# A change to a kernel

A Trainium2 kernel in Tile for eight cores. Each change is traced through the code before it is run; then its result is given, and at the end why.

## The inputs

From the reference program:

~~~python
D_MODEL = 1024
BATCH = 1
SEQ = 512
DEPTH = 2
GRID_W = 64
CTX_LEN = 256
Q_BLOCK = 128
ROPE_THETA = 10000.0
EPS = 1e-6
N_MOD = 6
N_BRANCH = 3
CONV_DIM = 512
CONV_WIDTH = 31
MLA_HEADS = 8
MLA_Q_RANK = 384
MLA_KV_RANK = 256
MLA_NOPE = 64
MLA_ROPE = 32
MLA_V = 64
MLA_QK = MLA_NOPE + MLA_ROPE
GQA_HEADS = 8
GQA_KV_HEADS = 2
GQA_HEAD_DIM = 64
GQA_GROUP = GQA_HEADS // GQA_KV_HEADS
D_FF = 2816
FFN_CONV_WIDTH = 3
MLA_SCALE = MLA_QK ** -0.5
GQA_SCALE = GQA_HEAD_DIM ** -0.5
SECTION_WIDTHS = (2 * CONV_DIM, MLA_Q_RANK, MLA_KV_RANK, MLA_ROPE,
                  GQA_HEADS * GQA_HEAD_DIM, GQA_KV_HEADS * GQA_HEAD_DIM, GQA_KV_HEADS * GQA_HEAD_DIM,
                  N_BRANCH * D_MODEL)
IN_COLS = 2 * CONV_DIM + MLA_Q_RANK + MLA_KV_RANK + MLA_ROPE + (GQA_HEADS + 2 * GQA_KV_HEADS) * GQA_HEAD_DIM + N_BRANCH * D_MODEL
kernel_name = 'hybrid_conv_mla_gqa_dit_trunk'
~~~

The reference program's inputs, by name, type and shape, before any split over the cores:

~~~text
x: bfloat16 [1, 512, 1024]
c: bfloat16 [1, 1024]
ctx: bfloat16 [1, 256, 1024]
c_ctx: bfloat16 [1024]
w_mod: bfloat16 [2, 1024, 6144]
b_mod: bfloat16 [2, 6144]
g_norm1: bfloat16 [2, 1024]
g_norm2: bfloat16 [2, 1024]
w_in: bfloat16 [2, 1024, 5536]
b_gate: bfloat16 [2, 3072]
conv_dw_w: bfloat16 [2, 31, 512]
conv_dw_b: bfloat16 [2, 512]
conv_ln_g: bfloat16 [2, 512]
conv_ln_b: bfloat16 [2, 512]
w_conv_out: bfloat16 [2, 512, 1024]
g_q_a: bfloat16 [2, 384]
w_q_b: bfloat16 [2, 384, 768]
g_kv_a: bfloat16 [2, 256]
w_kv_b: bfloat16 [2, 256, 1024]
g_mla_q: bfloat16 [2, 96]
g_mla_k: bfloat16 [2, 96]
w_mla_o: bfloat16 [2, 512, 1024]
g_gqa_q: bfloat16 [2, 64]
g_gqa_k: bfloat16 [2, 64]
w_gqa_o: bfloat16 [2, 512, 1024]
w_out: bfloat16 [2, 1024, 1024]
w_up: bfloat16 [2, 1024, 5632]
ffn_dw_w: bfloat16 [2, 3, 5632]
ffn_dw_b: bfloat16 [2, 5632]
w_down: bfloat16 [2, 2816, 1024]
~~~

## The kernel

This version passes the check below. Parts that the changes do not touch are left out, as marked.

~~~python
import ml_dtypes
import numpy as np
import concourse.bass as bass
from concourse import mybir
AF = mybir.ActivationFunctionType
ALU = mybir.AluOpType
AX = mybir.AxisListType
BF = mybir.dt.bfloat16
F32 = mybir.dt.float32
F16 = mybir.dt.float16
FR = mybir.dt.float32r
EIGHT = ("core_a", "core_b", "hbm")
EPS = 1e-6
FB = (128, 128, 96)
def input_shard_spec():
    last3 = (None, None, EIGHT)
    last2 = (None, EIGHT)
    return {
        "x": last3, "ctx": last3,
        "g_norm1": last2, "g_norm2": last2,
        "conv_dw_w": last3, "conv_dw_b": last2, "conv_ln_g": last2, "conv_ln_b": last2,
        "w_conv_out": last3,
        "w_mla_o": last3, "w_gqa_o": last3, "w_out": last3,
        "w_down": (None, EIGHT, None),
    }
def rope_tables(rot, rows, cols):
    nf = rot // 4
    inv = 1.0 / (10000.0 ** (np.arange(nf, dtype=np.float32) / nf))
    ar, ac = rows[:, None] * inv, cols[:, None] * inv
    ang = np.concatenate([ar, ar, ac, ac], axis=-1)
    return np.cos(ang).T, np.sin(ang).T
def build_consts():
    eye = np.eye(128, dtype=np.float32)
    sel = np.zeros((128, 2), np.float32)
    sel[0:64, 0] = 1.0
    sel[64:128, 1] = 1.0
    rows = np.repeat(np.arange(8), 64).astype(np.float32)
    cols = np.tile(np.arange(64), 8).astype(np.float32)
    own = np.zeros((8, 96, 192), np.float32)
    own[:, :32, 0:32] = 1.0
    own[:, :32, 64:128] = 1.0
    for rot, c0 in ((32, 0), (64, 64)):
        c, s = (a.T for a in rope_tables(rot, rows, cols))
        s = s.reshape(512, 2, 2, rot // 4) * np.array([-1.0, 1.0], np.float32)[None, None, :, None]
        for h in range(2):
            own[:, 32 + 32 * h:64 + 32 * h, c0:c0 + rot] = c.reshape(2, 8, 32, rot)[h]
            own[:, 32 + 32 * h:64 + 32 * h, c0 + rot:c0 + 2 * rot] = s.reshape(2, 8, 32, rot)[h]
    return (np.concatenate([eye, sel], 1).astype(ml_dtypes.bfloat16), eye, own)
class Stream:
    def __init__(self, i):
        self.i, self.name = i, "cab"[i]
        self.cond = 1 if i == 0 else 0
        self.sl = slice(256 * i, 256 * i + 256)
class Wide:
    def __init__(self, name, a, e):
        self.name, self.n, self.sl = name, e - a, slice(a, e)
        self.o = 0 if name == "c" else 2
        self.nb, self.nh = self.n // 128, self.n // 2
def kernel(tc, ins, outs):
    from contextlib import ExitStack
    with ExitStack() as es:
        K(tc, ins, outs, es).run()
class K:
    def __init__(self, tc, ins, outs, es):
        self.tc, self.nc, self.ins, self.outs = tc, tc.nc, ins, outs
        self.const = es.enter_context(tc.sbuf_pool(name="const", bufs=1))
        self.wp = es.enter_context(tc.sbuf_pool(name="wts", bufs=1))
        self.ex = es.enter_context(tc.sbuf_pool(name="exch", bufs=1))
        self.wk = es.enter_context(tc.sbuf_pool(name="work", bufs=1))
        self.wk2 = es.enter_context(tc.sbuf_pool(name="work2", bufs=2))
        self.wkb = es.enter_context(tc.sbuf_pool(name="workb", bufs=14))
        self.wkf = es.enter_context(tc.sbuf_pool(name="workf", bufs=8))
        self.pb = es.enter_context(tc.psum_pool(name="pbig", bufs=8))
        self.S = [Stream(i) for i in range(3)]
        self.C, self.X = Wide("c", 0, 256), Wide("x", 256, 768)
        self.es = es
        self.nsem = 0
        self.dsts = {}
        self.view = {}
    def big(self, dtype=F32):
        return self.pb.tile([128, 512], F32, name="big", tag="big")
    def small(self, dtype=F32, cols=512):
        return self.pb.tile([128, cols], dtype, name="sml", tag="big")
    def dst(self, name, shape, dtype=F16):
        if name not in self.dsts:
            self.dsts[name] = self.ex.tile(shape, dtype, name=name)
        return self.dsts[name]
    def gather(self, out, in_, pat, rearr=False, sizes=None):
        cc = self.cc
        sem = cc.sems[self.nsem]
        self.nsem += 1
        kw = {"rearrange": pat, "sizes": sizes} if rearr else {"repeat": pat}
        inc = cc.remote_dma_broadcast_einops(out, in_, remote_sem=sem, **kw)
        cc.wait_inc(sem, inc, acquire=[out])
    def rsq(self, out, ssq, scale, n, P=128):
        nc = self.nc
        v = self.wk2.tile([128, 32], F32, name="rsqv")
        nc.vector.tensor_scalar(v[0:P, 0:n], ssq, scale, EPS, ALU.mult, ALU.add)
        nc.gpsimd.tensor_tensor(out, v[0:P, 0:n], self.nhalf[0:P, 0:n], ALU.pow)
    def setup(self):
        nc, ins, const = self.nc, self.ins, self.const
        self.pid = nc.sync.partition_id()
        c1n, eyen, ownn = build_consts()
        d1, de, self.do = (nc.inline_tensor(a, name=n) for a, n in ((c1n, "kc1"), (eyen, "kce"), (ownn, "kco")))
        self.wrm = const.tile([128, 512], BF, name="wrm")
        nc.gpsimd.memset(self.wrm[:], 0.0)
        self.ones32 = const.tile([128, 1], F32, name="ones32")
        nc.vector.memset(self.ones32[:], 1.0)
        self.nhalf = const.tile([128, 32], F32, name="nhalf")
        nc.vector.memset(self.nhalf[:], -0.5)
        self.ones = const.tile([128, 1], BF, name="ones")
        nc.vector.memset(self.ones[:], 1.0)
        thw = const.tile([128, 1], F32, name="thw")
        nc.scalar.activation(thw[:], self.ones32[:], AF.Tanh)
        self.c1 = const.tile([128, 130], BF, name="c1")
        nc.sync.dma_start(out=self.c1[:], in_=d1[:, :])
        self.ident = self.c1[:, 0:128]
        self.selb = self.c1[:, 128:130]
        s1 = const.tile([16, 128], BF, name="s1")
        s1b = const.tile([16, 128], BF, name="s1b")
        xin = self.wk.tile([128, 6, 128], BF, name="xin")
        nc.scalar.dma_start(out=xin[:, 0:2, :], in_=ins["ctx"][0].rearrange("(b p) c -> p b c", p=128))
        nc.scalar.dma_start(out=xin[:, 2:6, :], in_=ins["x"][0].rearrange("(b p) c -> p b c", p=128))
        nc.scalar.dma_start(out=s1[0:8, :], in_=ins["c"][0, :].rearrange("(k p) -> k p", p=128))
        nc.scalar.dma_start(out=s1[8:16, :], in_=ins["c_ctx"][:].rearrange("(k p) -> k p", p=128))
        nc.scalar.dma_start(out=s1b[12:14, :], in_=ins["g_norm1"][:, :])
        nc.scalar.dma_start(out=s1b[14:16, :], in_=ins["g_norm2"][:, :])
        self.wmod = {}
        self.load_wmod0(0, 2, "w_dn")
        nc.sync.dma_start(out=s1b[0:6, :], in_=ins["b_mod"][0, :].rearrange("(j c) -> j c", j=6)[:, bass.ds(self.pid * 128, 128)])
        nc.sync.dma_start(out=s1b[6:12, :], in_=ins["b_mod"][1, bass.ds(self.pid * 768, 768)].rearrange("(k p) -> k p", p=128))
        self.W = {}
        self.setup0()
        self.p1 = const.tile([128, 16], F32, name="p1")
        self.xT = const.tile([128, 768], F32, name="xT")
        px = self.small(BF, 1024)
        for b in range(6):
            nc.tensor.transpose(px[:, b * 128:b * 128 + 128], xin[:, b, :], self.ident)
        sq = self.wkb.tile([128, 512], BF, name="sq", tag="wb")
        sqc = self.wkb.tile([128, 512], BF, name="sq", tag="wb")
        pt = self.small(BF, 1024)
        nc.tensor.transpose(pt[:, 0:16], s1[:, :], self.ident[0:16, 0:16])
        nc.scalar.activation(sqc[:, 0:256], px[:, 0:256], AF.Square)
        nc.scalar.activation(sq[:], px[:, 256:768], AF.Square)
        pc = const.tile([128, 16], F32, name="pcond")
        nc.vector.tensor_copy(pc[:], pt[:, 0:16])
        pc = pc[:]
        th = const.tile([128, 16], F32, name="thc")
        nc.scalar.activation(th[:], pc, AF.Tanh, scale=0.5)
        self.stats("st", [(sqc, 2), (sq, 4)])
        sc = const.tile([128, 16], F32, name="scf")
        nc.vector.scalar_tensor_tensor(sc[:], th[:], 1.0, pc, ALU.add, ALU.mult)
        self.sc = const.tile([128, 8, 2, 2], BF, name="sc")
        scv = sc[:].rearrange("p (s k) -> p k s", s=2)
        nc.vector.tensor_scalar(scv, scv, 0.5, None, ALU.mult)
        nc.vector.tensor_copy(self.sc[:, :, 0, :], scv)
        nc.vector.tensor_tensor(self.sc[:, :, 1, :], scv, self.sc[:, :, 0, :], ALU.subtract)
        nc.vector.tensor_copy(self.xT[:, 0:256], px[:, 0:256])
        nc.vector.tensor_copy(self.xT[:, 256:768], px[:, 256:768])
        pt = self.small(BF, 1024)
        nc.tensor.transpose(pt[:, 0:16], s1b[:, :], self.ident[0:16, 0:16])
        nc.scalar.copy(self.p1[:], pt[:, 0:16])
    def warm(self, n):
        ps = self.big()
        r = self.wrm
        for _ in range(n):
            self.nc.tensor.matmul(ps[:, 0:512], r[:, 0:128], r[:], start=True, stop=True)
    def idents(self):
        nc, const = self.nc, self.const
        self.identr = const.tile([128, 128], FR, name="identr")
        nc.vector.tensor_copy(self.identr[:], self.ident)
        self.identh = const.tile([128, 128], F16, name="identh")
        nc.vector.tensor_copy(self.identh[:], self.ident)
    def idents2(self):
        nc, const = self.nc, self.const
        self.sel = const.tile([128, 2], F16, name="sel")
        nc.vector.tensor_copy(self.sel[:], self.c1[:, 128:130])
        self.identf = const.tile([128, 128], F32, name="identf")
        nc.vector.tensor_copy(self.identf[:], self.ident)
        self.negid = const.tile([128, 128], BF, name="negid")
        nc.gpsimd.tensor_scalar(self.negid[:], self.ident, -1.0, None, ALU.mult)
        for br, P in (("m", 97), ("g", 65)):
            nc.scalar.copy(self.dsts["qk" + br][P - 1:P, 1, :], self.ones32[P - 1:P, :].to_broadcast([1, 768]))
    def load_wmod0(self, b0, b1, tag):
        t = self.wp.tile([128, b1 - b0, 8, 128], BF, name=f"w_mod0{b0}", tag=tag)
        if b0:
            self.hold(t)
        src = self.ins["w_mod"][0].rearrange("(k p) (j c) -> p j k c", p=128, j=6)
        for j in range(b0, b1):
            self.wmod[j] = t[:, j - b0]
            self.nc.sync.dma_start(out=t[:, j - b0], in_=src[:, j, :, bass.ds(self.pid * 128, 128)])
    def load_wmod(self):
        w = self.wmod_1 = self.wp.tile([128, 8, 768], BF, name="w_mod", tag="modup")
        self.hold(w)
        src = self.ins["w_mod"][1].rearrange("(k p) c -> p k c", p=128)
        for k in range(0, 8, 2):
            self.nc.sync.dma_start(out=w[:, k:k + 2, :], in_=src[:, k:k + 2, bass.ds(self.pid * 768, 768)])
    def hold(self, tile):
        ap = tile[:]
        while len(ap.shape) > 2:
            ap = ap[:, 0]
        self.nc.gpsimd.memset(ap[0:1, 0:1], 0.0)
    def param_loads(self):
        nc, ins, const, pid = self.nc, self.ins, self.const, self.pid
        ld = nc.sync.dma_start
        self.s2 = s2 = const.tile([80, 128], BF, name="s2")
        nc.gpsimd.memset(s2[:], 0.0)
        self.s2a = const.tile([10, 128], BF, name="s2a")
        self.s3 = s3 = const.tile([32, 128], BF, name="s3")
        nc.gpsimd.memset(s3[:], 0.0)
        self.gr = gr = const.tile([1, 2, 320], BF, name="grow")
        self.own = const.tile([96, 192], F32, name="own")
        yield
        ld(out=self.own[:], in_=self.do[bass.ds(pid, 1), :, :].rearrange("a p c -> (a p) c"))
        for nm, c0, w in (("g_mla_q", 0, 96), ("g_mla_k", 96, 96), ("g_gqa_q", 192, 64), ("g_gqa_k", 256, 64)):
            yield ld(out=gr[:, :, c0:c0 + w], in_=ins[nm][:, :].unsqueeze(0))
        yield ld(out=self.s2a[0:6, :], in_=ins["g_q_a"][:, :].rearrange("l (b c) -> (l b) c", c=128))
        yield ld(out=self.s2a[6:10, :], in_=ins["g_kv_a"][:, :].rearrange("l (b c) -> (l b) c", c=128))
        for l in range(2):
            yield ld(out=s3[16 * l:16 * l + 15, :], in_=ins["conv_dw_w"][l, 0:30, :].rearrange("(p q) c -> p (q c)", q=2))
            yield ld(out=s3[16 * l + 15:16 * l + 16, 0:64], in_=ins["conv_dw_w"][l, 30:31, :])
        for i, nm in enumerate(("conv_dw_b", "conv_ln_g", "conv_ln_b")):
            yield ld(out=s2[6 + 2 * i:8 + 2 * i, 0:64], in_=ins[nm][:, :])
        yield ld(out=s2[0:6, :], in_=ins["b_gate"][:, :].rearrange("l (b c) -> (l b) c", b=3)[:, bass.ds(pid * 128, 128)])
        for i in range(3):
            off = bass.ds(pid * 352 + 128 * i, FB[i])
            yield ld(out=s2[22 + 12 * i:34 + 12 * i, 0:FB[i]], in_=ins["ffn_dw_w"][:, :, :].rearrange("l t (h c) -> (l t h) c", h=2)[:, off])
            yield ld(out=s2[58 + 4 * i:62 + 4 * i, 0:FB[i]], in_=ins["ffn_dw_b"][:, :].rearrange("l (h c) -> (l h) c", h=2)[:, off])
    def setup2(self):
        nc, const = self.nc, self.const
        pt = self.small(BF, 1024)
        nc.tensor.transpose(pt[:, 0:80], self.s2[:, :], self.ident[0:80, 0:80])
        nc.tensor.transpose(pt[:, 80:112], self.s3[:, :], self.ident[0:32, 0:32])
        self.p2 = const.tile([128, 112], F32, name="p2")
        self.p2h = const.tile([128, 112], F32, name="p2h")
        nc.scalar.copy(self.p2[:], pt[:, 0:112])
        nc.scalar.copy(self.p2[64:128, 6:12], pt[0:64, 6:12])
        nc.gpsimd.tensor_scalar(self.p2h[:], self.p2[:], 0.5, None, ALU.mult)
    def setup1(self):
        nc, const = self.nc, self.const
        pt = self.small(BF, 1024)
        nc.tensor.transpose(pt[:, 0:10], self.s2a[:, :], self.ident[0:10, 0:10])
        self.p2a = const.tile([128, 10], F32, name="p2a")
        nc.scalar.copy(self.p2a[:], pt[:, 0:10])
        self.gb = const.tile([96, 2, 320], F32, name="gb")
        on = const.tile([1, 96], BF, name="onerow")
        nc.gpsimd.memset(on[:], 1.0)
        for l in range(2):
            pg = self.small()
            nc.tensor.matmul(pg[0:96, 0:320], on[:], self.gr[:, l, :], start=True, stop=True)
            nc.scalar.copy(self.gb[:, l, :], pg[0:96, 0:320])
    def setup0(self):
        nc, const = self.nc, self.const
        for br in "mg":
            nc.gpsimd.memset(self.dsts["v" + br][:], 1.0)
        self.y2 = {}
        for S in (self.C, self.X):
            y = const.tile([128, S.n + 32], F16, name="y2" + S.name)
            nc.gpsimd.memset(y[:], 0.0)
            self.y2[S.name] = y
    def P(self, l, nm, i=0, half=False, P=128):
        c = {"bg": 3 * l + i, "dwb": 6 + l, "lng": 8 + l, "lnb": 10 + l, "fw": 22 + i + 6 * l, "fb": 58 + i + 2 * l}[nm]
        t = self.p2h if half else self.p2
        return t[0:P, c:c + 1]
    def mod_tiles(self, l):
        if l not in self.mod:
            self.mod[l] = (self.const.tile([128, 6, 2], F32, name=f"mod{l}"), self.const.tile([128, 2, 2], F32, name=f"modA{l}"),
                           self.const.tile([128, 2], F32, name=f"g1h{l}"))
        return self.mod[l]
    def mod_derive(self, l, b0, b1):
        nc = self.nc
        m, A, g1h = self.mod[l]
        for i, (j, g) in enumerate(((1, 12), (4, 14))):
            if b0 <= j < b1:
                nc.vector.tensor_scalar(A[:, i, :], m[:, j, :], 1.0, self.p1[:, g + l:g + l + 1], ALU.add, ALU.mult)
        if b1 > 2:
            nc.vector.tensor_scalar(g1h[:], m[:, 2, :], 0.5, None, ALU.mult)
    def mods0(self, b0, b1):
        nc = self.nc
        ps = self.small()
        for b in range(b0, b1):
            for k in range(8):
                nc.tensor.matmul(ps[:, 4 * b:4 * b + 4], self.wmod[b][:, k, :], self.sc[:, k].rearrange("p a s -> p (a s)"), start=(k == 0 and b == b0), stop=(k == 7 and b == b1 - 1))
        m, A, g1h = self.mod_tiles(0)
        pv = ps[:, 0:24].rearrange("p (b a s) -> p b a s", a=2, s=2)
        mb = m[:, b0:b1]
        nc.vector.tensor_tensor(mb, pv[:, b0:b1, 0, :], self.p1[:, b0:b1].unsqueeze(2).to_broadcast([128, b1 - b0, 2]), ALU.add)
        nc.vector.tensor_tensor(mb, pv[:, b0:b1, 1, :], mb, ALU.add)
        self.mod_derive(0, b0, b1)
    def mods(self):
        nc = self.nc
        w = self.wmod_1
        ps = self.small()
        for k in range(8):
            for b in range(6):
                nc.tensor.matmul(ps[:, 4 * b:4 * b + 4], w[:, k, 128 * b:128 * b + 128], self.sc[:, k].rearrange("p a s -> p (a s)"), start=(k == 0 and b == 0), stop=(k == 7 and b == 5))
        pay = self.wk.tile([128, 6, 2], F32, name="modpay")
        pv = ps[:, 0:24].rearrange("p (b a s) -> p b a s", a=2, s=2)
        nc.vector.tensor_tensor(pay[:], pv[:, :, 0, :], self.p1[:, 6:12].unsqueeze(2).to_broadcast([128, 6, 2]), ALU.add)
        nc.vector.tensor_tensor(pay[:], pv[:, :, 1, :], pay[:], ALU.add)
        self.gather(self.dsts["modall"][:], pay[:].rearrange("p b s -> p (b s)"), "R p f -> S p R f")
    def mods_own(self):
        nc = self.nc
        m, _, _ = self.mod_tiles(1)
        vpid = nc.vector.partition_id()
        view = self.dsts["modall"][:].rearrange("p r f -> p (r f)").rearrange("p (j r s) -> p j r s", r=8, s=2)
        nc.vector.tensor_copy(m[:].unsqueeze(2), view[:, :, bass.ds(vpid, 1), :])
        self.mod_derive(1, 0, 6)
    def wtile(self, name, shape, hold=True, tag=None):
        t = self.W[name] = self.wp.tile(shape, BF, name=name, tag=tag or name)
        if hold:
            self.hold(t)
        return t
    def win(self, l):
        return self.ins["w_in"][l].rearrange("(k p) c -> p k c", p=128)
    SECS = (("kva", 384, 288), ("qa", 0, 384), ("gk", 1184, 256), ("gq", 672, 512))
    def weights_a0(self, l=0, hold=False, secs=(0, 1)):
        if 0 in secs:
            self.wlat = {}
        for i in secs:
            nm, c0, w = self.SECS[i]
            t = self.wlat[nm] = self.wtile("w_" + nm, [128, 8, w], hold)
            for k in ((0, 4) if w < 512 else (0, 2, 4, 6)):
                e = k + (4 if w < 512 else 2)
                self.nc.sync.dma_start(out=t[:, k:e, :], in_=self.win(l)[:, k:e, 1024 + c0:1024 + c0 + w])
            if l == 0 and nm == "qa":
                for _ in range(7):
                    next(self.plg)
    def weights_a1(self, l, hold):
        nc, ins = self.nc, self.ins
        wkvb = self.wtile("w_kvb", [128, 2, 1024], hold)
        nc.sync.dma_start(out=wkvb[:], in_=ins["w_kv_b"][l].rearrange("(k p) c -> p k c", p=128))
        wqb = self.wtile("w_qb", [128, 3, 768], hold)
        nc.sync.dma_start(out=wqb[:], in_=ins["w_q_b"][l].rearrange("(k p) c -> p k c", p=128))
    def weights_b(self, l, hold):
        nc, pid = self.nc, self.pid
        glu = self.wtile("w_glu", [128, 8, 128], hold)
        for h in range(2):
            nc.sync.dma_start(out=glu[:, :, 64 * h:64 * h + 64], in_=self.win(l)[:, :, bass.ds(pid * 64 + 512 * h, 64)])
    def weights_c(self, l):
        nc, ins, pid = self.nc, self.ins, self.pid
# ... lines 342 to 352 left out
    def weights_d0(self, l):
        nc, ins = self.nc, self.ins
        dn = self.wtile("w_dn", [128, 3, 1024])
        for i in range(3):
            nc.sync.dma_start(out=dn[0:FB[i], i, :], in_=ins["w_down"][l, 128 * i:128 * i + FB[i], :])
    def weights_d(self, l):
        nc, ins, pid = self.nc, self.ins, self.pid
        up = self.wtile("w_up", [128, 8, 2, 352], True, "modup")
        src = ins["w_up"][l].rearrange("(k p) c -> p k c", p=128)
        for k in range(0, 8, 4):
            for h in range(2):
                nc.sync.dma_start(out=up[:, k:k + 4, h, :], in_=src[:, k:k + 4, bass.ds(pid * 352 + 2816 * h, 352)])
    def diags(self, l):
        diag = self.W["diag"] = self.wp.tile([128, 16, 64], BF, name="diag")
        for q in range(2):
            self.nc.vector.tensor_tensor(
                diag[64 * q:64 * q + 64],
                self.ident[64 * q:64 * q + 64, 64 * q:64 * q + 64].unsqueeze(1).to_broadcast([64, 16, 64]),
                self.p2h[64 * q:64 * q + 64, 80 + 16 * l:96 + 16 * l].unsqueeze(2).to_broadcast([64, 16, 64]), ALU.mult)
    def square(self, sl, eng):
        sq = self.wkb.tile([128, 512], BF, name="sq", tag="wb")
        n = sl.stop - sl.start
        xs = self.xT[:, sl]
        if eng == "act":
            self.nc.scalar.activation(sq[:, 0:n], xs, AF.Square)
        else:
            self.nc.vector.tensor_tensor(sq[:, 0:n], xs, xs, ALU.mult)
        return sq
    def stats(self, name, sqs):
        nc = self.nc
        nb = sum(b for _, b in sqs)
        ps = self.small()
        c = 0
        for sq, k in sqs:
            for b in range(k):
                nc.tensor.matmul(ps[:, c:c + 1], sq[:, 128 * b:128 * b + 128], self.ones[:], start=True, stop=True)
                c += 1
        pay = self.wk2.tile([128, 8], F32, name="stpay")
        nc.vector.tensor_copy(pay[:, 0:nb], ps[:, 0:nb])
        self.gather(self.dsts[name][:], pay[:, 0:nb], "R p f -> S p R f")
    def norm_r(self, name, nb):
        nc = self.nc
        ssq = self.wk2.tile([128, 8], F32, name="ssq")
        nc.vector.tensor_reduce(ssq[:, 0:nb], self.dsts[name][:].rearrange("p r b -> p b r"), AX.X, ALU.add)
        v = self.wk2.tile([128, 8], F32, name="rsv")
        nc.vector.tensor_scalar(v[:, 0:nb], ssq[:, 0:nb], 1.0 / 1024, EPS, ALU.mult, ALU.add)
        rb = self.wk2.tile([128, 8], FR, name="rbn", bufs=3)
        nc.gpsimd.tensor_tensor(rb[:, 0:nb], v[:, 0:nb], self.nhalf[:, 0:nb], ALU.pow)
        return rb
    def norm_bc(self, rb, b0):
        nc = self.nc
        bc = self.big()
        for b in range(2):
            nc.tensor.matmul(bc[:, 128 * b:128 * b + 128], rb[:, b0 + b:b0 + b + 1].to_broadcast([128, 128]), self.identr[:], start=True, stop=True)
        return bc
    def norm1(self, l, S, bc):
        nc = self.nc
        m, A, _ = self.mod[l]
        t = self.wkf.tile([128, 512], F32, name="nt", tag="wf")
        nc.vector.scalar_tensor_tensor(t[:, 0:256], self.xT[:, S.sl], A[:, 0, S.cond:S.cond + 1], bc[:, 0:256], ALU.mult, ALU.mult)
        bias = m[:, 0, S.cond:S.cond + 1]
        hv = self.hpay[:, :, :, 32 * S.i:32 * S.i + 32]
        tv = t[:, 0:256].rearrange("p (s c) -> p s c", s=8)
        nc.scalar.activation(hv[:, :, 0, :], tv, AF.Identity, bias=bias)
        return lambda: nc.vector.scalar_tensor_tensor(hv[:, :, 1, :], tv, bias, hv[:, :, 0, :], ALU.add, ALU.subtract)
    def send_h1(self, l, mid=None):
        self.gather(self.dsts["ht"][:], self.hpay[:], "R p S i c -> S p R i c", True)
        if mid:
            mid()
        for i in range(l, 3):
            self.gather(self.dsts["e1"][:, :, 256 * i:256 * i + 256], self.hpay[:, :, 0, 32 * i:32 * i + 32], "R p a c -> S p R (a c)")
    def norm2(self, l, S, bc):
        nc = self.nc
        t = self.wkf.tile([128, 512], F32, name="nt", tag="wf")
        m, A, _ = self.mod[l]
        nc.vector.scalar_tensor_tensor(t[:, 0:256], self.xT[:, S.sl], A[:, 1, S.cond:S.cond + 1], bc[:, 0:256], ALU.mult, ALU.mult)
        h = self.wk.tile([128, 256], F16, name="hown" + S.name)
        nc.scalar.activation(h[:], t[:, 0:256], AF.Identity, bias=m[:, 3, S.cond:S.cond + 1])
        self.gather(self.dsts["e2"][:, :, S.sl], h[:], "R p c -> S p R c")
    def rope_gains(self, l):
        nc = self.nc
        self.tab = {}
        for nm, g0, nope, rot, c0 in (("mq", 0, 64, 32, 0), ("mk", 96, 64, 32, 0), ("gq", 192, 0, 64, 64), ("gk", 256, 0, 64, 64)):
            d = nope + rot
            g = self.gb[:, l, g0:g0 + d]
            C = self.wk.tile([96, d], F32, name="tc" + nm)
# ... lines 439 to 441 left out
            Sn = self.wk.tile([96, rot], F32, name="ts" + nm)
# ... lines 443 to 445 left out
            for h in range(2):
                nc.gpsimd.tensor_tensor(sv[:, :, h, :], ov[:, :, h, :], gv[:, :, 1 - h, :], ALU.mult)
            self.tab[nm] = (C, Sn)
    def rope(self, out, src, nm, nh, nope, tab=None):
        nc = self.nc
        C, Sn = tab or self.tab[nm]
        d = C.shape[1]
        rot = d - nope
        nc.vector.tensor_tensor(out, src, C[:, :].unsqueeze(1).to_broadcast([96, nh, d]), ALU.mult)
        sw = self.wkf.tile([96, 512], F32, name="sw", tag="wf")
# ... lines 456 to 462 left out
    def qkv(self, l):
        nc, W = self.nc, self.W
        ht = self.dsts["ht"]
        T = 96
        def sec(nm):
            w = self.wlat[nm]
            wd = w.shape[2]
            ps = self.big()
            for k in range(8):
                for i in range(2):
                    nc.tensor.matmul(ps[0:T, 0:wd], ht[:, k, i, :], w[:, k, :], start=(k == 0 and i == 0), stop=(k == 7 and i == 1))
            return ps
        ms = self.wk.tile([T, 32], F32, name="ms")
        rs = self.wk.tile([T, 32], F32, name="rs")
        ep = self.wk.tile([T, 32], F32, name="ep")
        new = lambda nm, dt=F32, w=512: self.wkf.tile([T, w], dt, name=nm, tag="wf")
        def rsqrt(a, b):
            nc.vector.tensor_scalar(ep[:, a:b], ms[:, a:b], EPS, None, ALU.add)
            nc.gpsimd.tensor_tensor(rs[:, a:b], ep[:, a:b], self.nhalf[0:T, a:b], ALU.pow)
        def bc(ap, h, d):
            return ap.unsqueeze(2).to_broadcast([T, h, d])
        def tr(src, h, d, ps, c):
            nc.tensor.matmul(ps[0:d, c * T:c * T + T], src[:, h, :], self.identr[0:T, 0:T], start=True, stop=True)
        heads = lambda ap, d: ap.rearrange("p (h d) -> p h d", d=d)
        pkva = sec("kva")
# ... lines 488 to 495 left out
        la = self.wk.tile([T, 640], F32, name="latn")
        nc.scalar.activation(la[:, 0:384], pqa[0:T, 0:384], AF.Identity, scale=rs[:, 0:1])
        nc.vector.tensor_scalar(la[:, 384:640], pkva[0:T, 0:256], rs[:, 1:2], None, ALU.mult)
        kr = self.wk.tile([T, 32], F32, name="krt")
# ... lines 500 to 502 left out
        vp = self.wk.tile([T, 8, 64], F16, name="vpay", tag="vpay", bufs=2)
# ... lines 504 to 506 left out
        nc.vector.tensor_reduce(ms[:, 28:30], heads(sq[:, 0:128], 64), AX.X, ALU.add)
        self.gather(self.dsts["vg"][:, :, 0:64], vp[:], "R (b p) S c -> S (R p) b c", True, dict(p=16))
        tk = self.wk.tile([T, 2, 64], F32, name="tgk")
        self.rope(tk[:], heads(pgk[0:T, 0:128], 64), "gk", 2, 0)
# ... lines 511 to 516 left out
        l32 = self.wk.tile([128, 5, T], F32, name="l32")
        lh = self.wk.tile([128, 2, 5, T], F16, name="lath")
# ... lines 519 to 542 left out
        trk = self.wk.tile([T, 2, 64], FR, name="trgk")
# ... lines 544 to 551 left out
        vp = self.wk.tile([T, 8, 64], F16, name="vpay", tag="vpay", bufs=2)
        for b in range(2):
            nc.scalar.copy(vp[:, 4 * b:4 * b + 4, :], pk[b][:, :, 64:128])
        self.gather(self.dsts["vm"][:, :, 0:64], vp[:], "R (b p) S c -> S (R p) b c", True, dict(p=16))
        for c, s_ in sqs:
            nc.vector.tensor_reduce(ms[:, c:c + 4], s_, AX.X, ALU.add)
        yield "up"
        gp = self.wk.tile([64, 8, 2, T], FR, name="gpay", tag="xp", bufs=2)
        ps = self.big()
        for h in range(2):
            tr(trk, h, 64, ps, h)
        nc.scalar.copy(gp[:, :, 1, :].rearrange("p (a g) c -> p a g c", a=2), ps[0:64, 0:2 * T].rearrange("p (a c) -> p a c", a=2).unsqueeze(2).to_broadcast([64, 2, 4, T]))
        for b in range(2):
            ps = self.big()
            for h in range(4):
                tr(trq, 4 * b + h, 64, ps, h)
            nc.scalar.copy(gp[:, 4 * b:4 * b + 4, 0, :], ps[0:64, 0:4 * T].rearrange("p (h c) -> p h c", h=4))
        self.gather(self.dsts["qkg"][0:64], gp[:], "R d S s (b p) -> S d s (b R p)", True, dict(p=16))
        tk = []
        for b in range(2):
            t = heads(new("tmk")[:, 0:256], 64)
            nc.vector.tensor_tensor(t, pk[b][:, :, 0:64], Ck[:, 0:64].unsqueeze(1).to_broadcast([T, 4, 64]), ALU.mult)
            tk.append(t)
        for b in range(2):
            s_ = heads(new("sqmq")[:, 0:384], 96)
            nc.scalar.activation(s_, pq[b], AF.Square, scale=96 ** -0.5)
            nc.vector.tensor_reduce(ms[:, 4 + 4 * b:8 + 4 * b], s_, AX.X, ALU.add)
        nc.vector.tensor_scalar(ms[:, 12:20], ms[:, 12:20], ms[:, 2:3], None, ALU.add)
        rsqrt(4, 20)
        yield "gqa"
        tm = []
        for b in range(2):
            t = heads(new("tmq")[:, 0:384], 96)
            self.rope(t, pq[b], "mq", 4, 64)
            tm.append(t)
        trm, trm2 = [], []
        for b in range(2):
            o = heads(new("trmk", FR)[:, 0:384], 96)
            r = rs[:, 12 + 4 * b:16 + 4 * b]
            nc.vector.tensor_tensor(o[:, :, 0:64], tk[b], bc(r, 4, 64), ALU.mult)
            nc.vector.tensor_tensor(o[:, :, 64:96], kr[:].unsqueeze(1).to_broadcast([T, 4, 32]), bc(r, 4, 32), ALU.mult)
            trm2.append(o)
        for b in range(2):
            o = heads(new("trmq", FR)[:, 0:384], 96)
            nc.vector.tensor_tensor(o, tm[b], bc(rs[:, 4 + 4 * b:8 + 4 * b], 4, 96), ALU.mult)
            trm.append(o)
        yield "mla"
        mp = self.wk.tile([96, 8, 2, T], FR, name="mlapay", tag="xp", bufs=2)
        for i, src in ((1, trm2), (0, trm)):
            for b in range(2):
                ps = self.big()
                for h in range(4):
                    tr(src[b], h, 96, ps, h)
                dst, sv = mp[:, 4 * b:4 * b + 4, i, :], ps[0:96, 0:4 * T].rearrange("p (h c) -> p h c", h=4)
                if b:
                    nc.vector.tensor_copy(dst, sv)
                else:
                    nc.scalar.copy(dst, sv)
        self.gather(self.dsts["qkm"][0:96], mp[:], "R d S s (b p) -> S d s (b R p)", True, dict(p=16))
    def att_max(self, S, br):
        nc = self.nc
        P = 96 if br == "m" else 64
        qk = self.dsts["qk" + br]
        q0 = S.sl.start
        parts = ((0, 256),) if S.cond else ((0, 384), (384, 768))
        mx = self.wk2.tile([128, 2, 2], F32, name="mx")
        nm = self.wk2.tile([128, 2], BF, name="nm", bufs=4)
        for b in range(2):
            for j, (a, e) in enumerate(parts):
                ps = self.big()
                nc.tensor.matmul(ps[:, 0:e - a], qk[0:P, 0, q0 + 128 * b:q0 + 128 * b + 128], qk[0:P, 1, a:e], start=True, stop=True)
                nc.vector.reduce_max(nm[:, b:b + 1] if S.cond else mx[:, b, j:j + 1], ps[:, 0:e - a], axis=AX.X)
        if not S.cond:
            nc.vector.tensor_reduce(nm[:], mx[:], AX.X, ALU.max)
        return nm
    def att_row(self, S, br, nm):
        nc = self.nc
        P = 96 if br == "m" else 64
        pm = self.small()
        for b in range(2):
            nc.tensor.matmul(pm[P:P + 1, 128 * b:128 * b + 128], nm[:, b:b + 1], self.negid[:], start=True, stop=True, tile_position=(0, P))
        nc.scalar.copy(self.dsts["qk" + br][P:P + 1, 0, S.sl], pm[P:P + 1, 0:256])
    def att_main(self, S, br):
        nc = self.nc
        scale = 96 ** -0.5 if br == "m" else 64 ** -0.5
        qk, va = self.dsts["qk" + br], self.dsts["v" + br]
        nch = 2 if S.cond else 6
        po = self.big()
        pts = []
        def pv(b):
            for q in range(2):
                nc.tensor.matmul(po[:, 65 * q:65 * q + 65], pts[b][:, 128 * q:128 * q + 128], va[:, b, 0:65], start=(b == 0 and q == 0), stop=(b == nch - 1 and q == 1))
        for b in range(nch):
            ps = self.big()
            nc.tensor.matmul(ps[:, 0:256], qk[:, 1, 128 * b:128 * b + 128], qk[:, 0, S.sl], start=True, stop=True)
            p = self.wkb.tile([128, 512], BF, name="p", tag="wb")
            nc.scalar.activation(p[:, 0:256], ps[:, 0:256], AF.Exp, scale=scale)
            pts.append(p)
            if b >= 2:
                pv(b - 2)
        for b in range(max(0, nch - 2), nch):
            pv(b)
        return po
    def att_norm(self, po):
        nc = self.nc
        ov = po[:, 0:130].rearrange("p (q d) -> p q d", d=65)
        rc = self.wk2.tile([128, 2, 1], F32, name="rc")
        nc.vector.reciprocal(rc[:], ov[:, :, 64:65])
        o = self.wk2.tile([128, 2, 64], F16, name="onorm", bufs=3)
        nc.vector.tensor_tensor(o[:], ov[:, :, 0:64], rc[:].to_broadcast([128, 2, 64]), ALU.mult)
        return o
    def att_out(self, S, br, o, opay):
        nc = self.nc
        o0 = 0 if br == "m" else 64
        pt = self.small(F16, 1024)
        for q in range(2):
            nc.tensor.transpose(pt[o0:o0 + 64, 128 * q:128 * q + 128], o[:, q, :], self.identh[:])
        nc.scalar.copy(opay[o0:o0 + 64, :].rearrange("p (r b t) -> p b r t", r=8, t=16),
                       pt[o0:o0 + 64, 0:256].rearrange("p (b r t) -> p b r t", r=8, t=16))
    def proj(self, ps, w, c0, M, h, n):
        for k in range(8):
            self.nc.tensor.matmul(ps[0:M, 0:n], w[:, k, c0:c0 + M], h[:, k, :], start=(k == 0), stop=(k == 7))
    def conv_glu(self, l, S):
        nc, W = self.nc, self.W
        n, nh = S.n, S.nh
        ps = self.big()
        self.proj(ps, W["w_glu"], 0, 128, self.dsts["e1"][:, :, S.sl], n)
        th = self.wkb.tile([64, 512], F16, name="gth", tag="wb")
        nc.scalar.activation(th[:, 0:n], ps[64:128, 0:n], AF.Tanh, scale=0.5)
        y = self.y2[S.name]
        nc.vector.scalar_tensor_tensor(y[0:64, 15:15 + n], th[:, 0:n], 1.0, ps[0:64, 0:n], ALU.add, ALU.mult)
        nc.vector.tensor_copy(y[64:128, 14:14 + n], y[0:64, 15:15 + n])
    def conv_taps(self, l, S):
        nc, W = self.nc, self.W
        n, nh = S.n, S.nh
        y = self.y2[S.name]
        pc = self.big()
        for t in range(16):
            for hf in range(2):
                nc.tensor.matmul(pc[64 * hf:64 * hf + 64, 0:nh], W["diag"][:, t, :], y[:, 2 * t + nh * hf:2 * t + nh * hf + nh], start=(t == 0), stop=(t == 15))
        yb = self.wk.tile([128, nh], F16, name="yb" + S.name)
        sq = self.wk2.tile([128, 256], BF, name="ysq")
        nc.scalar.activation(yb[:], pc[:, 0:nh], AF.Identity, bias=self.P(l, "dwb"))
        nc.scalar.activation(sq[:, 0:nh], pc[:, 0:nh], AF.Square, bias=self.P(l, "dwb"))
        st = self.small()
        hb = nh // 128
        for i, (t, sel) in enumerate(((yb, self.sel), (sq, self.selb))):
            for b in range(hb):
                c = i * S.nb + 2 * b
                nc.tensor.matmul(st[:, c:c + 2], t[:, 128 * b:128 * b + 128], sel, start=True, stop=True)
        nc.vector.tensor_copy(self.lnpay[:, :, S.o:S.o + S.nb], st[:, 0:2 * S.nb].rearrange("p (i b) -> p i b", i=2))
        if S.o:
            self.gather(self.dsts["ln"][:], self.lnpay[:].rearrange("p i b -> p (i b)"), "R p f -> S p R f")
        return yb
    def conv_r(self):
        nc = self.nc
        s = self.wk2.tile([128, 2, 6], F32, name="lns")
        nc.vector.tensor_reduce(s[:].rearrange("p i b -> p (i b)"), self.dsts["ln"][:].rearrange("p r b -> p b r"), AX.X, ALU.add)
        d = nc.vector
        v = self.wk2.tile([128, 4, 6], F32, name="lnv4")
        mu, mq, va, r = (v[:, k] for k in range(4))
        d.tensor_scalar(s[:], s[:], 1.0 / 512, None, ALU.mult)
        d.tensor_tensor(mq, s[:, 0], s[:, 0], ALU.mult)
        d.tensor_tensor(va, s[:, 1], mq, ALU.subtract)
        d.tensor_scalar(va, va, 0.0, EPS, ALU.max, ALU.add)
        nc.gpsimd.tensor_tensor(r, va, self.nhalf[:, 0:6], ALU.pow)
        rb = self.wk2.tile([128, 2, 6], F16, name="lnrb")
        d.tensor_copy(rb[:, 0], r)
        d.scalar_tensor_tensor(rb[:, 1], r, -1.0, s[:, 0], ALU.mult, ALU.mult)
        return rb
    def conv_b(self, l, S, yb, rb):
        nc = self.nc
        n, nh, nb = S.n, S.nh, S.nb
        hb = nh // 128
        bc = self.big()
        for i in range(2):
            for hf in range(2):
                for b in range(hb):
                    c = S.o + 2 * b + hf
                    nc.tensor.matmul(bc[64 * hf:64 * hf + 64, i * nh + 128 * b:i * nh + 128 * b + 128], rb[:, i, c:c + 1].to_broadcast([128, 64]), self.identh, start=True, stop=True)
        t = self.wkf.tile([128, 512], F32, name="lnt", tag="wf")
        nc.vector.tensor_tensor(t[:, 0:nh], yb[:], bc[:, 0:nh], ALU.mult)
        nc.vector.tensor_tensor(t[:, 0:nh], t[:, 0:nh], bc[:, nh:2 * nh], ALU.add)
        v = self.wkf.tile([128, 512], F32, name="lnv", tag="wf")
        nc.vector.tensor_scalar(v[:, 0:nh], t[:, 0:nh], self.P(l, "lng", half=True), self.P(l, "lnb", half=True), ALU.mult, ALU.add)
        th = self.wkf.tile([128, 512], F32, name="lnth", tag="wf")
        nc.scalar.activation(th[:, 0:nh], v[:, 0:nh], AF.Tanh)
        ypay = self.wk.tile([128, nh], F16, name="ypay" + S.name)
        nc.vector.scalar_tensor_tensor(ypay[:], th[:, 0:nh], 1.0, v[:, 0:nh], ALU.add, ALU.mult)
        ya = self.dst("y" + S.name, [128, 8, nh])
        self.gather(ya[:], ypay[:], "R p c -> S p R c")
    def gate_tile(self, S):
        return self.wk.tile([128, 3, S.n], F16, name="gate" + S.name, tag="gate" + S.name)
    def gates(self, l, S, T, blocks=(0, 1, 2)):
        nc = self.nc
        n = S.n
        for b in blocks:
            ps = self.big()
            self.proj(ps, self.W["w_gate"], 128 * b, 128, self.dsts["e1"][:, :, S.sl], n)
            nc.scalar.activation(T[:, b, :], ps[:, 0:n], AF.Tanh, scale=0.5, bias=self.P(l, "bg", b, True))
    def merge_a(self, l, S, T):
        nc, W = self.nc, self.W
# ... lines 754 to 760 left out
        u = self.wk.tile([128, n], F16, name="mu0" + S.name)
# ... lines 762 to 764 left out
    def merge(self, l, S, T, u0):
        nc, W = self.nc, self.W
        oa = self.dsts["e2"]
        u = [self.wkb.tile([128, 512], F16, name=f"mu{i}", tag="wb") for i in range(2)]
# ... lines 769 to 776 left out
        mp = self.wk2.tile([128, 256], F16, name="mpay")
        nc.vector.tensor_tensor(mp[:], u[0][:, 0:256], u[1][:, 0:256], ALU.add)
        self.gather(self.dsts["e1"][:, :, S.sl], mp[:], "R p c -> S p R c")
    def outproj(self, l, S):
        nc = self.nc
        ps = self.big()
        self.proj(ps, self.W["w_out"], 0, 128, self.dsts["e1"][:, :, S.sl], 256)
        xt = self.xT[:, S.sl]
        nc.vector.scalar_tensor_tensor(xt, ps[:, 0:256], self.mod[l][2][:, S.cond:S.cond + 1], xt, ALU.mult, ALU.add)
    def ffn_up(self, l, S):
        nc, up = self.nc, self.W["w_up"]
        h = self.dsts["e2"]
        a, e = {0: (0, 256), 1: (256, 513), 2: (511, 768)}[S.i]
        n, o = e - a, S.sl.start - a
        lo, hi = 1 - o, min(256, n - o - 1)
        F = self.wk2.tile([128, 3, 256], F16, name="F", bufs=3)
        for i, M in enumerate(FB):
            pss, cs = [], []
            for hf in (1, 0):
                ps = self.big()
                for k in range(8):
                    nc.tensor.matmul(ps[0:M, 0:n], up[:, k, hf, 128 * i:128 * i + M], h[:, k, a:e], start=(k == 0), stop=(k == 7))
                half = hf == 1
                w = [self.P(l, "fw", 12 * i + 2 * t + hf, half, M) for t in range(3)]
                c = self.wkf.tile([128, 256], F32, name=f"cv{hf}", tag="wf")
# ... lines 802 to 811 left out
    def ffn_gate(self):
        nc = self.nc
        if self.pend is None:
            return
        F, i, M, (g, a) = self.pend
        self.pend = None
        th = self.wkb.tile([128, 512], F16, name="fth", tag="wb")
        nc.scalar.activation(th[0:M, 0:256], g[0:M, :], AF.Tanh)
        nc.vector.scalar_tensor_tensor(g[0:M, :], th[0:M, 0:256], 1.0, g[0:M, :], ALU.add, ALU.mult)
        nc.gpsimd.tensor_tensor(F[0:M, i, :], g[0:M, :], a[0:M, :], ALU.mult)
    def ffn_down(self, l, S, F):
        nc, dn = self.nc, self.W["w_dn"]
        rp = self.wk.tile([128, 8, 256], F16, name="rspay", tag="xp", bufs=2)
        for j in range(0, 8, 2):
# ... lines 826 to 832 left out
            else:
                nc.scalar.copy(rp[:, j:j + 2, :], sv)
        self.gather(self.dsts["e1"][:, :, S.sl], rp[:], "R p S c -> S p R c", True)
    def ffn_res(self, l, S):
        nc = self.nc
        ra = self.dsts["e1"]
        ps = self.big()
        for k in range(8):
            nc.tensor.matmul(ps[:, 0:256], self.identh[:], ra[:, k, S.sl], start=(k == 0), stop=(k == 7))
        xt = self.xT[:, S.sl]
        nc.vector.scalar_tensor_tensor(xt, ps[:, 0:256], self.mod[l][0][:, 5, S.cond:S.cond + 1], xt, ALU.mult, ALU.add)
    def declare(self):
# ... lines 845 to 853 left out
        for S in self.S:
            self.dst("st" + S.name, [128, 8, 2], F32)
        for W in (self.C, self.X):
            self.dst("y" + W.name, [128, 8, W.nh])
        self.hpay = self.wk.tile([128, 8, 2, 96], F16, name="hpay")
        self.dst("ln", [128, 8, 12], F32)
        self.lnpay = self.wk.tile([128, 2, 6], F32, name="lnpay")
        self.mod = {}
        self.pend = None
    def run(self):
        tc, nc = self.tc, self.nc
        self.declare()
        with tc.collective(replica_groups=[list(range(8))], shared_outs=[t[:] for t in self.dsts.values()], sems=56) as cc:
            self.cc = cc
            ms = tc.manual_schedule()
            ms.__enter__()
            self.setup()
            for l in range(2):
                self.layer(l)
            flat = self.dsts["e2"].bitcast(BF)[:].rearrange("p r c -> p (r c)") if False else self.dsts["e2"][:].rearrange("p r c -> p (r c)").bitcast(BF)
            oas = []
            for S in self.S[1:]:
                self.ffn_res(1, S)
                xb = self.wkb.tile([128, 512], BF, name="xb", tag="wb")
                nc.scalar.copy(xb[:, 0:256], self.xT[:, S.sl])
                pt = self.small(BF, 1024)
                for b in range(2):
                    nc.tensor.transpose(pt[:, 128 * b:128 * b + 128], xb[:, 128 * b:128 * b + 128], self.ident)
                op = self.wk2.tile([128, 2, 128], BF, name="op")
                nc.vector.tensor_copy(op[:], pt[:, 0:256].rearrange("p (b c) -> p b c", c=128))
                oa = flat[:, 2048 * (S.i - 1):2048 * S.i].rearrange("p (b c) -> p b c", b=2)
                self.gather(oa, op[:], "R p b c -> S p b (R c)")
                oas.append(oa)
            ms.__exit__(None, None, None)
        ov = self.outs[0][0].rearrange("(h b p) c -> h p b c", h=2, p=128)
        for h, oa in enumerate(oas):
            (nc.sync, nc.scalar)[h].dma_start(out=ov[h], in_=oa)
    def until(self, gen, mark):
        for m in gen:
            if m == mark:
                break
    def layer(self, l):
        C, X = self.C, self.X
        c, a, b = self.S
        SS = self.S[l:]
        if l == 0:
            self.plg = self.param_loads()
            next(self.plg)
            self.idents()
            self.weights_a0(0, True)
            self.mods0(0, 2)
            rb = self.norm_r("st", 6)
            bcs = [self.norm_bc(rb, 2 * i) for i in range(3)]
            los = [self.norm1(0, S, bcs[S.i]) for S in SS]
            for lo in los:
                lo()
            self.warm(11)
            self.send_h1(0, lambda: self.weights_a0(0, True, (2, 3)))
            self.idents2()
            self.weights_a1(0, True)
            for _ in self.plg:
                pass
            self.weights_b(0, True)
        else:
            rb, los = {}, {}
            def res(S):
                self.ffn_res(0, S)
                return self.square(S.sl, "act")
            def bc(S):
                return self.norm_bc(self.norm_r("st" + S.name, 2), 0)
            sc = res(c)
            sa = res(a)
            self.stats("stc", [(sc, 2)])
            self.stats("sta", [(sa, 2)])
            sb = res(b)
            lo = [self.norm1(1, c, bc(c))]
            self.stats("stb", [(sb, 2)])
            lo.append(self.norm1(1, a, bc(a)))
            lo[0]()
            lo[1]()
            self.norm1(1, b, bc(b))()
            self.warm(5)
            self.send_h1(1)
        self.weights_c(l)
        if l == 0:
            self.load_wmod0(2, 5, "w_dn")
            self.load_wmod0(5, 6, "mod05")
            self.load_wmod()
        q = self.qkv(l)
        self.until(q, "kva")
        if l == 0:
            self.setup1()
        self.rope_gains(l)
        if l:
            self.diags(l)
        T = {W.name: self.gate_tile(W) for W in ((C, X) if l == 0 else (X,))}
        yb, u = {}, {}
        self.until(q, "lat")
        if l == 0:
            self.setup2()
            self.diags(l)
            self.conv_glu(l, C)
            self.until(q, "up")
            self.conv_glu(l, X)
            yb["c"] = self.conv_taps(l, C)
            self.mods0(2, 6)
            self.until(q, "gqa")
            yb["x"] = self.conv_taps(l, X)
            self.until(q, "mla")
            self.gates(l, X, T["x"], (0, 1))
            self.until(q, None)
        else:
            self.gates(l, X, T["x"], (0,))
            self.until(q, "up")
            self.conv_glu(l, X)
            self.until(q, "gqa")
            yb["x"] = self.conv_taps(l, X)
            self.until(q, "mla")
            self.gates(l, X, T["x"], (1,))
            self.until(q, None)
        self.weights_d0(l)
        op = {S.i: self.wk.tile([128, 256], F16, name="opay" + S.name) for S in SS}
        nm, po = {}, {}
        for S in SS:
            nm[S.i] = self.att_max(S, "g")
            if S is SS[0]:
                rc = self.conv_r()
        for S in SS:
            self.att_row(S, "g", nm[S.i])
        self.gates(l, X, T["x"], (2,))
        for W in ((C, X) if l == 0 else (X,)):
            self.conv_b(l, W, yb[W.name], rc)
        if l == 0:
            self.mods()
            self.gates(l, C, T["c"])
            self.mods_own()
        self.weights_d(l)
        for S in SS:
            po[S.i] = self.att_main(S, "g")
            nm[S.i] = self.att_max(S, "m")
        on = {S.i: self.att_norm(po[S.i]) for S in SS}
        for S in SS:
            self.att_row(S, "m", nm[S.i])
        for S in SS:
            self.att_out(S, "g", on[S.i], op[S.i])
        def main(S):
            return self.att_norm(self.att_main(S, "m"))
        def out(S, o):
            self.att_out(S, "m", o, op[S.i])
            self.gather(self.dsts["e2"][:, :, S.sl], op[S.i][:], "R p c -> S p R c")
        def merge(S):
            W = C if S.cond else X
            x0 = S.sl.start - W.sl.start
            self.merge(l, S, T[W.name][:, :, x0:x0 + 256], u[W.name][:, x0:x0 + 256])
        def outp(S):
            self.outproj(l, S)
            return self.square(S.sl, "act")
        def stat(S, sq):
            self.stats("st" + S.name, [(sq, 2)])
        def norm2(S):
            self.norm2(l, S, self.norm_bc(self.norm_r("st" + S.name, 2), 0))
        F = {}
        if l == 0:
            oc = main(c)
            oa = main(a)
            out(c, oc)
            ob = main(b)
            out(a, oa)
            u["c"] = self.merge_a(l, C, T["c"])
            out(b, ob)
            merge(c)
            u["x"] = self.merge_a(l, X, T["x"])
            merge(a)
            merge(b)
            sc = outp(c)
            sa = outp(a)
            stat(c, sc)
            stat(a, sa)
            sb = outp(b)
            norm2(c)
            stat(b, sb)
            norm2(a)
            norm2(b)
            self.warm(4)
            self.weights_a0(1, True, (0, 1, 2, 3))
            self.weights_a1(1, True)
            self.weights_b(1, True)
            F[0] = self.ffn_up(l, c)
            F[1] = self.ffn_up(l, a)
            self.ffn_down(l, c, F[0])
            F[2] = self.ffn_up(l, b)
            self.ffn_down(l, a, F[1])
            self.ffn_gate()
            self.ffn_down(l, b, F[2])
        else:
            oa = main(a)
            ob = main(b)
            out(a, oa)
            u["x"] = self.merge_a(l, X, T["x"])
            out(b, ob)
            merge(a)
            merge(b)
# ... lines 1056 to 1068 left out
~~~

## The check

Each version is built for the chip and then run in the instruction-level simulator with its race detector on. The run must end, and the outputs must be finite and agree with the reference within bounds. A version can fail by a data race, a semaphore race, a deadlock, NaN or inf, wrong values, a read of memory that it has not written, or a refusal by the build. The simulator fills memory that was never written with NaN and refuses most reads of bytes that still belong to an earlier tile. Tile gives a tile its slot at its first write; tiles of one tag take their slots in the order in which the code first writes them, while other ready work may be reordered; a deadlock over slots is found when the kernel is built.

## Change 1, to the kernel above

~~~diff
--- before.py
+++ after.py
@@ -102,7 +102,7 @@
         self.pid = nc.sync.partition_id()
         c1n, eyen, ownn = build_consts()
         d1, de, self.do = (nc.inline_tensor(a, name=n) for a, n in ((c1n, "kc1"), (eyen, "kce"), (ownn, "kco")))
-        self.wrm = const.tile([128, 512], BF, name="wrm")
+        self.wrm = const.tile([128, 256], BF, name="wrm")
         nc.gpsimd.memset(self.wrm[:], 0.0)
         self.ones32 = const.tile([128, 1], F32, name="ones32")
         nc.vector.memset(self.ones32[:], 1.0)
@@ -164,7 +164,8 @@
         ps = self.big()
         r = self.wrm
         for _ in range(n):
-            self.nc.tensor.matmul(ps[:, 0:512], r[:, 0:128], r[:], start=True, stop=True)
+            for c in (0, 256):
+                self.nc.tensor.matmul(ps[:, c:c + 256], r[:, 0:128], r[:], start=True, stop=True)
     def idents(self):
         nc, const = self.nc, self.const
         self.identr = const.tile([128, 128], FR, name="identr")
@@ -615,7 +616,7 @@
         q0 = S.sl.start
         parts = ((0, 256),) if S.cond else ((0, 384), (384, 768))
         mx = self.wk2.tile([128, 2, 2], F32, name="mx")
-        nm = self.wk2.tile([128, 2], BF, name="nm", bufs=4)
+        nm = self.wk2.tile([128, 2], BF, name="nm", bufs=6)
         for b in range(2):
             for j, (a, e) in enumerate(parts):
                 ps = self.big()
@@ -910,10 +911,10 @@
             self.warm(11)
             self.send_h1(0, lambda: self.weights_a0(0, True, (2, 3)))
             self.idents2()
+            self.weights_b(0, True)
             self.weights_a1(0, True)
             for _ in self.plg:
                 pass
-            self.weights_b(0, True)
         else:
             rb, los = {}, {}
             def res(S):
@@ -950,13 +951,12 @@
         yb, u = {}, {}
         self.until(q, "lat")
         if l == 0:
+            self.conv_glu(l, C)
+            self.until(q, "up")
             self.setup2()
             self.diags(l)
-            self.conv_glu(l, C)
-            self.until(q, "up")
             self.conv_glu(l, X)
             yb["c"] = self.conv_taps(l, C)
-            self.mods0(2, 6)
             self.until(q, "gqa")
             yb["x"] = self.conv_taps(l, X)
             self.until(q, "mla")
@@ -976,24 +976,26 @@
         nm, po = {}, {}
         for S in SS:
             nm[S.i] = self.att_max(S, "g")
-            if S is SS[0]:
-                rc = self.conv_r()
+        rc = self.conv_r()
+        self.gates(l, X, T["x"], (2,))
         for S in SS:
             self.att_row(S, "g", nm[S.i])
-        self.gates(l, X, T["x"], (2,))
+        if l == 0:
+            self.gates(l, C, T["c"])
+        for S in SS:
+            nm[S.i] = self.att_max(S, "m")
         for W in ((C, X) if l == 0 else (X,)):
             self.conv_b(l, W, yb[W.name], rc)
         if l == 0:
+            self.mods0(2, 6)
             self.mods()
-            self.gates(l, C, T["c"])
             self.mods_own()
+        for S in SS:
+            self.att_row(S, "m", nm[S.i])
         self.weights_d(l)
         for S in SS:
             po[S.i] = self.att_main(S, "g")
-            nm[S.i] = self.att_max(S, "m")
         on = {S.i: self.att_norm(po[S.i]) for S in SS}
-        for S in SS:
-            self.att_row(S, "m", nm[S.i])
         for S in SS:
             self.att_out(S, "g", on[S.i], op[S.i])
         def main(S):
~~~

### Trace

1. Hunks in order.
 - `wrm` shrinks to 256 columns, and `warm` issues two 256-column matmuls into one `big` bank.
 - `nm` goes from 4 to 6 buffers.
 - `weights_b(0)` moves ahead of `weights_a1(0)` and the remaining `plg` loads.
 - `conv_glu(C)` and `until "up"` move ahead of `setup2` and `diags`. `mods0(2, 6)` leaves this place.
 - `conv_r`, the third X gate and the C gates move around the `att_row` g loop. `att_max` m moves before `conv_b`.
 - `mods0(2, 6)` lands after `conv_b`. `att_row` m moves ahead of `weights_d` and `att_main` g.

2. Does `warm` leave its tile? `r[:]` is [128, 256], the outputs are `ps[:, 0:256]` and `ps[:, 256:512]`, and `r[:, 0:128]` is inside `wrm`. Both halves lie in one 2 KiB bank. The second `start=True` clears only bits, per the Trainium skill's PSUM page, and nothing accumulates there. The memset covers all 256 columns. This closes.

3. Are six `nm` slots enough? For l=0, `att_max` g makes three tiles, read by `att_row` g. `att_max` m makes three more, read by `att_row` m. At most six are live. For l=1 there are two plus two. Each added slot is a few bytes per partition, before padding.

4. Does `weights_b` early use anything missing? It holds `w_glu` with a gpsimd memset and issues two loads using `self.pid`, set in `setup`. Its tag is its own at l=0. The `plg` loads still finish being issued before `setup1` and `setup2` in code, and their tiles `s2` and `s3` carry tracked dependencies.

5. Does `conv_glu(C)` need `p2`? It reads `w_glu`, `e1` and `y2`, with `scale=0.5` and no `self.P`. `diags` reads `p2h` and still follows `setup2`. `conv_taps`, which reads `W["diag"]` and `P(l, "dwb")`, follows both.

6. Do the moved attention steps read live data? `att_max` m reads `qkm` rows 0:96, gathered at the end of `qkv`, and `until(q, None)` is earlier in code. `att_row` m writes row 96 of part 0 before `att_main` m. In `att_row` g, each `nm[S.i]` is consumed before the m loop overwrites the dictionary entry. The C gates write `T["c"]`, created earlier, and read `w_gate` and `p2h`. No stale name results.

7. Who owns tag `w_dn`? `wp` has `bufs=1`. At l=0 its sequence is:
 - `load_wmod0(0, 2, "w_dn")`, read by `mods0(0, 2)`.
 - `load_wmod0(2, 5, "w_dn")`, tile M, holding `wmod[2]`, `wmod[3]` and `wmod[4]`.
 - `weights_d0(0)`, tile D, by `wtile("w_dn", [128, 3, 1024])`.

 D's first write is `self.hold(t)`, a gpsimd memset, so it needs M released. M is released after its last reader, and its readers are the matmuls of `mods0(2, 6)` for b=2, 3, 4 over k=0..7.

8. Where is that reader now? `self.weights_d0(l)` stands right after `until(q, None)`. `mods0(2, 6)` stands after the `conv_b` loop, so D's hold precedes every read of M in code. Before the change the reader was ahead of it.

9. Could PE reach `mods0` while gpsimd stands at the hold? The body is under `tc.manual_schedule()`, taken here as keeping each engine's written order. The gpsimd queue is then: memset of D, then `conv_r`'s `nc.gpsimd.tensor_tensor(r, va, self.nhalf[:, 0:6], ALU.pow)`. VectorE copies `r` into `rb`. PE's `conv_b` matmuls take `rb[:, i, c:c + 1]`. Only after those come the `mods0` matmuls on PE.

10. The chain closes: memset D waits for `mods0`; `mods0` is behind `conv_b` on PE; `conv_b` waits for `rb`; `rb` waits for the pow; the pow is behind memset D on gpsimd. With one slot nothing breaks it. The manual schedule, taken as in step 9, keeps the written order on gpsimd and on PE, so neither side overtakes.

11. Would l=1 or `modup` matter? `mods()` still precedes `weights_d(l)`, so `w_mod` is read before `w_up` takes its slot. `wmod[5]` sits in `mod05`; its printed use raises no second conflict. The interior of `weights_c` is left out, and the cycle does not need it. At l=1 no `mods0` runs.

12. Do gathers stay matched? `mods0` issues none, and `conv_b` then `mods` keep their order, so `nsem` numbering is unchanged and equal on all cores.

13. The finding is the single `w_dn` slot: D is first written while M still has unissued readers behind a dependence on the same gpsimd queue. It holds for l=0 on every core and every timing. It would dissolve only if gpsimd or PE work were reordered across the manual schedule. No value or race fault competes with it. The forecast is a slot deadlock, found when the kernel is built.

Verdict before the run: it deadlocks (chance of passing: 4 in 100).

### Result

The version deadlocked.

~~~text
concourse.bass_interp.DeadlockException: Deadlock detected!
Tile w_dn_817 (needed by I-818, InstMemset from kernel.py::203) is waiting for a slot of tag 'w_dn' (without tag= or offset=, a tile's tag is its name) of pool 'wts' (bufs=1); all of that tag's slots are held by w_mod02_380.
Tile big_957 (needed by I-958, InstMatmult from kernel.py::623) is waiting for a slot of tag 'big' (without tag= or offset=, a tile's tag is its name) of pool 'pbig' (bufs=8); all of that tag's slots are held by big_928, big_931, big_936, big_939, big_942, big_945, big_951, big_954.
If the tiles on a line above must be live at the same time, raise bufs= for their tag or give some of them another tag.
Core 0, ins I-819, InstDMACopy from kernel.py::358 deadlocked waiting for instruction I-818, InstMemset from kernel.py::203 to complete in instruction I-819
Core 0, ins I-820, InstDMACopy from kernel.py::358 deadlocked waiting for instruction I-819, InstDMACopy from kernel.py::358 to start in instruction I-820
Core 0, ins I-821, InstDMACopy from kernel.py::358 deadlocked waiting for instruction I-820, InstDMACopy from kernel.py::358 to start in instruction I-821
Core 0, ins I-870, InstTensorTensor from kernel.py::718 deadlocked waiting for instruction I-818, InstMemset from kernel.py::203 to start in instruction I-870
Core 0, ins I-872, InstTensorCopy from kernel.py::720 deadlocked waiting for instruction I-870, InstTensorTensor from kernel.py::718 to complete in instruction I-872
Core 0, ins I-873, InstTensorScalarPtr from kernel.py::721 deadlocked waiting for instruction I-870, InstTensorTensor from kernel.py::718 to complete in instruction I-873
Core 0, ins I-873, InstTensorScalarPtr from kernel.py::721 deadlocked waiting for instruction I-872, InstTensorCopy from kernel.py::720 to start in instruction I-873
Core 0, ins I-930, InstTensorReduce from kernel.py::624 deadlocked waiting for instruction I-873, InstTensorScalarPtr from kernel.py::721 to start in instruction I-930
[cut]
~~~

## Trying a fix

Steps 7 to 10 found it: I-818 is the memset of `w_dn_817` waiting on `w_mod02_380`, and I-870 is the pow behind it. `weights_d0(l)` must follow `mods0(2, 6)`; moving it keeps the late `mods0`. `big_957` only waits behind VectorE, stalled at I-872.

~~~diff
--- before.py
+++ after.py
@@ -972,5 +972,4 @@
             self.gates(l, X, T["x"], (1,))
             self.until(q, None)
-        self.weights_d0(l)
         op = {S.i: self.wk.tile([128, 256], F16, name="opay" + S.name) for S in SS}
         nm, po = {}, {}
@@ -993,4 +992,5 @@
         for S in SS:
             self.att_row(S, "m", nm[S.i])
+        self.weights_d0(l)
         self.weights_d(l)
         for S in SS:
~~~

The hold on `w_dn` now follows the pow of `conv_r` in the gpsimd order, and every matmul that reads the old tile is written ahead of it without needing it. `ffn_down` still comes later in both layers. The ten `att_max` m tiles then drain through eight banks as VectorE advances. The remaining risk is a fault hidden by the deadlock; it looks small. Chance of passing: 88 in 100.

The patched version passed the check.

The run confirms the cure: with `weights_d0(l)` moved behind `mods0(2, 6)`, to the line before `weights_d(l)`, the version passes; it was not run on a chip. The patch keeps the late `mods0(2, 6)` and gives up the early queueing of the `w_down` loads, in both layers. `weights_d0(l)` could also stand directly after the branch that holds `mods0(2, 6)`, ahead of the `att_row` m loop; no run tested that place.

## Why change 1 failed

The deciding rule comes from the message and the code: a one-slot tag cannot pass to its next tile while the old tile's readers stand behind work that waits, through data or queue order, for that next tile's first write. Before the change, `mods0(2, 6)` stood ahead of `until(q, "gqa")`, so its matmuls were written before the hold in `weights_d0(l)`.

On a chip. The build stops while the instructions are being ordered, so no program exists and nothing reaches a chip.

The trace in hindsight. The forecast was right. Steps 7 to 10 decided it: the shared `w_dn` slot, the hold placed ahead of its reader, and the pow caught behind the hold on gpsimd.

Step 10 closed the PE side through `conv_b`, which is a true dependence. The message shows an earlier stop: `att_max` m already blocks on `big` slots, because its reductions stand behind `conv_r` on VectorE. Step 6 checked those calls for stale data only and missed this link.

Step 9 assumed that `manual_schedule` keeps each engine's order. The line "I-870 ... waiting for instruction I-818 ... to start" settles that for gpsimd, and the line for I-930 does so for VectorE; the printed part has no such line for PE. The other moved calls also stand in the patched version, so the doubts of steps 2 to 6 and 12 close for the check.

To carry over. When a call that reads a tile is moved later under a manual schedule, find the next tile of the same one-slot tag and check that its first write still comes after the moved reads. If it does not, follow what stands behind that write on its engine to see whether the reads depend on it.
